# A change to a kernel

A Trainium2 kernel in Tile for eight cores. Each change is traced through the code before it is run; then its result is given, and at the end why.

## The inputs

From the reference program:

~~~python
D_MODEL = 1024
BATCH = 1
SEQ = 256
DEPTH = 1
HEAD_DIM = 128
DN_HEADS = 4
DN_WIDTH = DN_HEADS * HEAD_DIM
DN_CONV = 4
DN_CHUNK = 64
MB_HEADS = 4
MB_WIDTH = MB_HEADS * HEAD_DIM
MB_BLOCK = 256
MB_TOPK = 3
MB_QCHUNK = 32
ROPE_THETA = 500000.0
ROPE_DIM = HEAD_DIM // 4
N_EXPERTS = 32
TOP_K = 4
D_FF = D_MODEL
SWIGLU_LIMIT = 7.0
SWIGLU_ALPHA = 1.702
MOE_ROWS = 256
NORM_EPS = 1e-6
IN_SPLITS = (DN_WIDTH, DN_WIDTH, DN_WIDTH, DN_WIDTH, DN_HEADS, DN_HEADS,
             MB_WIDTH, MB_WIDTH, MB_WIDTH, D_MODEL, D_MODEL)
IN_WIDTH = 4 * DN_WIDTH + 2 * DN_HEADS + 3 * MB_WIDTH + 2 * D_MODEL
kernel_name = 'hybrid_deltanet_moba_moe_block'
_drawn_inputs = setup_float32
def setup_float32(seed: int = 0) -> dict:
    key = jax.random.key(0)
    ks = jax.random.split(key, 24)
    f32 = jnp.float32
    L, D = DEPTH, D_MODEL
    def nrm(k, shape, fan_in):
        return jax.random.normal(k, shape, f32) * (fan_in ** -0.5)
    def gain(k, shape):
        return 1.0 + 0.05 * jax.random.normal(k, shape, f32)
    dt = jnp.exp(jax.random.uniform(ks[12], (L, DN_HEADS), f32, np.log(1e-3), np.log(1e-1)))
    return {
        'x': jax.random.normal(ks[0], (BATCH, SEQ, D), f32),
        'c': jax.random.normal(ks[1], (BATCH, D), f32),
        'w_ada': nrm(ks[2], (L, D, 6 * D), D),
        'b_ada': 0.02 * jax.random.normal(ks[3], (L, 6 * D), f32),
        'g_pre_mix': gain(ks[4], (L, D)),
        'g_post_mix': gain(ks[5], (L, D)),
        'g_pre_ffn': gain(ks[6], (L, D)),
        'g_post_ffn': gain(ks[7], (L, D)),
        'w_in': nrm(ks[8], (L, D, IN_WIDTH), D),
        'conv_w': nrm(ks[9], (L, DN_CONV, 3 * DN_WIDTH), DN_CONV),
        'a_log': jnp.log(jax.random.uniform(ks[10], (L, DN_HEADS), f32, 1.0, 16.0)),
        'dt_bias': dt + jnp.log(-jnp.expm1(-dt)),
        'g_dn_out': gain(ks[11], (L, HEAD_DIM)),
        'w_br_a': nrm(ks[13], (L, DN_WIDTH, D), DN_WIDTH),
        'w_br_b': nrm(ks[14], (L, MB_WIDTH, D), MB_WIDTH),
        'w_o': nrm(ks[15], (L, D, D), D),
        'w_router': nrm(ks[16], (L, D, N_EXPERTS), D),
        'b_router': 0.01 * jax.random.normal(ks[17], (L, N_EXPERTS), f32),
        'w_gu': nrm(ks[18], (L, N_EXPERTS, D, 2 * D_FF), D),
        'b_gu': 0.01 * jax.random.normal(ks[19], (L, N_EXPERTS, 2 * D_FF), f32),
        'w_down': nrm(ks[20], (L, N_EXPERTS, D_FF, D), D_FF),
        'b_down': 0.01 * jax.random.normal(ks[21], (L, N_EXPERTS, D), f32),
    }
def setup_float32(seed=0):
    import zlib
    import numpy as np
    out = dict(_drawn_inputs(seed))
    spreads = {}
    factors = {'b_gu': 8.0, 'b_down': 8.0}
    for name, (base, spread) in spreads.items():
        noise = np.random.default_rng([zlib.crc32(name.encode()), seed]).standard_normal(out[name].shape)
        drawn = base * np.exp(spread * noise) if base else spread * noise
        out[name] = __import__('jax').numpy.asarray(drawn.astype(out[name].dtype))
    for name, factor in factors.items():
        out[name] = (out[name] * factor).astype(out[name].dtype)
    return out
def setup_inputs():
    return {k: jnp.asarray(v).astype(jnp.bfloat16) for k, v in setup_float32(0).items()}
~~~

## The kernel

This version passes the check below. Parts that the changes do not touch are left out, as marked.

~~~python
import numpy as np
import ml_dtypes
from concourse import mybir, bass
ALL8 = ("core_a", "core_b", "hbm")
BF = mybir.dt.bfloat16
F32 = mybir.dt.float32
AF = mybir.ActivationFunctionType
OP = mybir.AluOpType
AX = mybir.AxisListType
NEG = -1.0e30
EPS = 1e-6
GROUPS = [list(range(8))]
def input_shard_spec():
    return {
        "w_ada": (None, None, ALL8),
        "a_log": (None, ("core_b", "hbm")),
        "dt_bias": (None, ("core_b", "hbm")),
        "w_br_a": (None, None, ALL8),
        "w_br_b": (None, None, ALL8),
        "w_o": (None, ALL8, None),
        "w_gu": (None, ALL8, None, None),
        "b_gu": (None, ALL8, None),
        "w_down": (None, ALL8, None, None),
    }
def _tables():
    p = np.arange(128)[:, None]
    f = np.arange(128)[None, :]
    f32 = np.zeros((128, 512), np.float32)
    f32[:, 0:128] = np.where(f >= p, 0.0, NEG)
    f32[:, 256:384] = np.where(f <= p, 0.0, NEG)
    f32[:, 384:512] = np.eye(128)
    bf = np.zeros((128, 128 * 9 + 32), np.float32)
    bf[:, 0:128] = np.eye(128)
    bf[:, 128:256] = f > p
    for n in range(7):
        s = 1 << n
        same = (p // (2 * s)) == (f // (2 * s))
        bf[:, 256 + n * 128:384 + n * 128] = same & (p % (2 * s) < s) & (f % (2 * s) >= s)
    bf[0:32, 1152:1184] = np.eye(32)
    half = 16
    inv = np.float32(500000.0) ** (-np.arange(half, dtype=np.float32) / np.float32(half))
    ang = np.arange(256, dtype=np.float32)[:, None] * inv[None, :].astype(np.float32)
    cos, sin = np.cos(ang).T, np.sin(ang).T
    rope = np.zeros((32, 512), np.float32)
    rope[0:16, 0:256] = cos
    rope[16:32, 0:256] = cos
    rope[0:16, 256:512] = -sin
    rope[16:32, 256:512] = sin
    return f32, bf.astype(ml_dtypes.bfloat16), rope
def kernel(tc, ins, outs):
    nc = tc.nc
    V, S, T, G = nc.vector, nc.scalar, nc.tensor, nc.gpsimd
# ... lines 53 to 55 left out
    roped = nc.inline_tensor(ropet, name="tabrope")
    pid_sp = nc.sync.partition_id()
    pid_v = nc.vector.partition_id()
    h_sp, t_sp = pid_sp & 3, pid_sp >> 2
    h_v, t_v = pid_v & 3, pid_v >> 2
    import contextlib
    ctx = contextlib.ExitStack()
    with ctx:
        cp = ctx.enter_context(tc.sbuf_pool(name="const", bufs=1))
        wp = ctx.enter_context(tc.sbuf_pool(name="wstream", bufs=2))
        idb = cp.tile([128, 1184], BF, name="idb")
        S.dma_start(out=idb[:], in_=bfd[:, :])
        ident = idb[:, 0:128]
        vecs = cp.tile([88, 128], BF, name="vecs")
        S.dma_start(out=vecs[80:88, :], in_=ins["c"][0].rearrange("(k p) -> k p", p=128))
        S.dma_start(out=vecs[0:48, :], in_=ins["b_ada"][0].rearrange("(k p) -> k p", p=128))
        for i, nm in enumerate(["g_pre_mix", "g_post_mix", "g_pre_ffn", "g_post_ffn"]):
            S.dma_start(out=vecs[48 + 8 * i:56 + 8 * i, :], in_=ins[nm][0].rearrange("(k p) -> k p", p=128))
        es1 = contextlib.ExitStack()
        xp = es1.enter_context(tc.sbuf_pool(name="xp", bufs=1))
        xt = xp.tile([128, 2, 1024], BF, name="xt")
        nc.sync.dma_start(out=xt[:], in_=ins["x"][0].rearrange("(t p) d -> p t d", p=128))
        wada = xp.tile([128, 8, 768], BF, name="wada")
        nc.sync.dma_start(out=wada[:], in_=ins["w_ada"][0].rearrange("(k p) f -> p k f", p=128))
        w_in = ins["w_in"][0].rearrange("(k p) f -> p k f", p=128)
        wi = cp.tile([128, 8, 768], BF, name="wi")
        for j in range(4):
            off = t_sp * (2056 if j < 3 else 1544) + h_sp * 128 + j * 512
            off = nc.s_assert_within(off, 0, 5512)
            nc.sync.dma_start(out=wi[:, :, j * 128:(j + 1) * 128], in_=w_in[:, :, bass.ds(off, 128)])
        wab = cp.tile([128, 8, 8], BF, name="wab")
        S.dma_start(out=wab[:], in_=w_in[:, :, 2048:2056])
        for j in range(2):
            off = nc.s_assert_within(pid_sp * 128 + (3592 + 1024 * j), 0, 5512)
            nc.sync.dma_start(out=wi[:, :, 512 + j * 128:640 + j * 128], in_=w_in[:, :, bass.ds(off, 128)])
        cw12 = cp.tile([12, 128], BF, name="cw12")
        cwd = ins["conv_w"][0].rearrange("k (s f) -> k s f", s=3)
        for s_ in range(3):
            nc.sync.dma_start(out=cw12[s_ * 4:(s_ + 1) * 4, :], in_=cwd[:, s_, bass.ds(h_sp * 128, 128)])
        al = cp.tile([1, 2], BF, name="al")
        S.dma_start(out=al[:, 0:1], in_=ins["a_log"][:, :])
        S.dma_start(out=al[:, 1:2], in_=ins["dt_bias"][:, :])
        gdn = cp.tile([1, 128], BF, name="gdn")
        S.dma_start(out=gdn[:], in_=ins["g_dn_out"][:, :])
        rope = cp.tile([32, 512], F32, name="rope")
        nc.sync.dma_start(out=rope[:], in_=roped[:, :])
        tf = cp.tile([128, 512], F32, name="tf")
        nc.sync.dma_start(out=tf[:], in_=f32d[:, :])
        identf = tf[:, 384:512]
        wbr = cp.tile([128, 8, 128], BF, name="wbr")
        nc.sync.dma_start(out=wbr[:, 0:4, :], in_=ins["w_br_a"][0].rearrange("(k p) f -> p k f", p=128))
        nc.sync.dma_start(out=wbr[:, 4:8, :], in_=ins["w_br_b"][0].rearrange("(k p) f -> p k f", p=128))
        wo = cp.tile([128, 1024], BF, name="wo")
        nc.sync.dma_start(out=wo[:], in_=ins["w_o"][0])
        wr = cp.tile([128, 8, 32], BF, name="wr")
        S.dma_start(out=wr[:], in_=ins["w_router"][0].rearrange("(k p) f -> p k f", p=128))
        br = cp.tile([1, 32], BF, name="br")
        S.dma_start(out=br[:], in_=ins["b_router"][:, :])
        bgu = cp.tile([64, 128], BF, name="bgu")
        S.dma_start(out=bgu[:], in_=ins["b_gu"][0].rearrange("e (m p) -> (e m) p", p=128))
        bdn = cp.tile([32, 1024], BF, name="bdn")
        S.dma_start(out=bdn[:], in_=ins["b_down"][0])
        onesb = cp.tile([128, 128], BF, name="onesb")
        V.memset(onesb[:], 1.0)
        onesf = cp.tile([128, 256], F32, name="onesf")
        V.memset(onesf[:], 1.0)
        epst = cp.tile([128, 2], F32, name="epst")
        V.memset(epst[:, 0:1], EPS)
        V.memset(epst[:, 1:2], 4 * EPS)
        mhalf = cp.tile([128, 2], F32, name="mhalf")
        V.memset(mhalf[:], -0.5)
        modall = cp.tile([128, 48], F32, name="modall")
        vT = cp.tile([128, 88], F32, name="vT")
        hT = cp.tile([128, 8, 256], BF, name="hT")
        xnT = cp.tile([128, 8, 256], F32, name="xnT")
        xT = cp.tile([128, 8, 256], BF, name="xT")
        bguT = cp.tile([128, 64], F32, name="bguT")
        with tc.psum_pool(name="ps1", bufs=1) as ps, tc.sbuf_pool(name="s1", bufs=1) as sp:
            pT = ps.tile([128, 88], BF, name="pT")
            T.transpose(pT[:], vecs[:], ident[0:88, 0:88])
            V.tensor_copy(vT[:], pT[:])
            th = sp.tile([128, 8], F32, name="th")
            S.activation(th[:], vT[:, 80:88], AF.Tanh, scale=0.5)
            sc = sp.tile([128, 8], F32, name="sc")
            V.scalar_tensor_tensor(sc[:], th[:], 1.0, vT[:, 80:88], OP.add, OP.mult)
            sc2 = sp.tile([128, 8, 2], BF, name="sc2")
            V.tensor_scalar(sc2[:, :, 0], sc[:], 0.5, None, OP.mult)
            V.scalar_tensor_tensor(sc2[:, :, 1], sc[:], 0.5, sc2[:, :, 0], OP.mult, OP.subtract)
            pm = ps.tile([128, 6, 2], F32, name="pm")
# ... lines 145 to 147 left out
            msnd = sp.tile([128, 6], F32, name="msnd")
            V.tensor_reduce(msnd[:], pm[:], AX.X, OP.add)
            mrec = sp.tile([128, 8, 6], F32, name="mrec")
            with tc.collective(replica_groups=GROUPS, shared_outs=[mrec[:]], sems=1) as cc:
                (recv,) = cc.sems
                inc = cc.remote_dma_broadcast_einops(mrec[:], msnd[:], remote_sem=recv, repeat="R p f -> S p R f")
                cc.wait_inc(recv, inc, acquire=[mrec[:]])
            V.tensor_tensor(modall[:], mrec[:].rearrange("p r f -> p (r f)"), vT[:, 0:48], OP.add)
            sq = sp.tile([128, 1024], BF, name="sq")
            ss = sp.tile([128, 2], F32, name="ss")
# ... lines 158 to 160 left out
            rs = sp.tile([128, 2], F32, name="rs")
            G.tensor_tensor(rs[:], ss[:], mhalf[:], OP.pow)
            prow = ps.tile([128, 256], F32, name="prow")
            for t in range(2):
                dg = sp.tile([128, 128], F32, name=f"dg{t}")
                V.tensor_scalar(dg[:], ident, rs[:, t:t + 1], None, OP.mult)
                T.matmul(prow[:, t * 128:(t + 1) * 128], onesf[:, 0:128], dg[:], start=True, stop=True)
            rrow = sp.tile([128, 256], F32, name="rrow")
            V.tensor_copy(rrow[:], prow[:])
            for t in range(2):
                px = ps.tile([128, 8, 128], BF, name=f"px{t}")
# ... lines 172 to 176 left out
            pb = ps.tile([128, 64], BF, name="pb")
# ... lines 178 to 181 left out
        gsm = cp.tile([128, 8], F32, name="gsm")
        V.scalar_tensor_tensor(gsm[:], mod(1), 1.0, vT[:, 48:56], OP.add, OP.mult)
        ggm = cp.tile([128, 8], F32, name="ggm")
        V.tensor_tensor(ggm[:], mod(2), vT[:, 56:64], OP.mult)
        gsf = cp.tile([128, 8], F32, name="gsf")
        V.scalar_tensor_tensor(gsf[:], mod(4), 1.0, vT[:, 64:72], OP.add, OP.mult)
        ggf = cp.tile([128, 8], F32, name="ggf")
# ... lines 189 to 191 left out
        xown = cp.tile([128, 8, 32], F32, name="xown")
        V.tensor_copy(xown[:], xT[:, :, bass.ds(pid_v * 32, 32)])
        oall = cp.tile([128, 8, 256], BF, name="oall")
        tg = cp.tile([128, 2, 256], F32, name="tg")
        with tc.sbuf_pool(name="s2", bufs=1) as sp:
            raw = sp.tile([128, 4, 256], F32, name="raw")
            rawb = sp.tile([128, 256], BF, name="rawb")
            brow = sp.tile([128, 256], F32, name="brow")
            arow = sp.tile([128, 256], F32, name="arow")
            cw = sp.tile([128, 12], F32, name="cw")
            alb = sp.tile([128, 2], F32, name="alb")
            gdc = sp.tile([128, 1], F32, name="gdc")
            pqs = sp.tile([32, 2, 256], F32, name="pqs")
            wp2 = sp.tile([128, 8, 2, 32], BF, name="wp2")
# ... lines 206 to 208 left out
            wab2 = sp.tile([128, 8, 2, 128], BF, name="wab2")
            for j in range(2):
                V.tensor_copy(wab2[:, :, j, :], wab[:, :, bass.ds(h_v + 4 * j, 1)].to_broadcast([128, 8, 128]))
            with tc.psum_pool(name="ps2", bufs=1) as ps:
                pc = ps.tile([128, 16], BF, name="pc")
                T.transpose(pc[:, 0:12], cw12[:], ident[0:12, 0:12])
                V.tensor_copy(cw[:], pc[:, 0:12])
                pal = ps.tile([128, 4], F32, name="pal")
# ... lines 217 to 220 left out
                pqk = ps.tile([128, 2, 256], F32, name="pqk")
                pvz = ps.tile([128, 2, 256], F32, name="pvz")
                pgt = ps.tile([128, 2, 256], F32, name="pgt")
                pab = ps.tile([128, 2, 256], F32, name="pab")
                pro = ps.tile([32, 2, 256], F32, name="pro")
# ... lines 226 to 243 left out
            both = sp.tile([128, 2, 256], BF, name="both")
            with tc.psum_pool(name="psm", bufs=1) as ps:
                qkb = sp.tile([128, 2, 256], BF, name="qkb")
                G.tensor_copy(qkb[32:64], raw[32:64, 0:2, :])
                G.tensor_copy(qkb[64:128], raw[64:128, 0:2, :])
                r1 = sp.tile([32, 2, 256], F32, name="r1")
# ... lines 250 to 252 left out
                pvt = ps.tile([128, 2, 128], BF, name="pvt")
                for t in range(2):
                    T.transpose(pvt[:, t, :], rawb[:, t * 128:(t + 1) * 128], ident)
                vtok = sp.tile([128, 2, 128], BF, name="vtok")
                V.tensor_copy(vtok[:], pvt[:])
                plg = ps.tile([128, 384], F32, name="plg")
                T.matmul(plg[:, 0:128], qkb[:, 0, 0:128], qkb[:, 1, 0:128], start=True, stop=True)
                T.matmul(plg[:, 128:384], qkb[:, 0, 128:256], qkb[:, 1, :], start=True, stop=True)
                lg = sp.tile([128, 384], F32, name="lg")
# ... lines 262 to 265 left out
                nm = sp.tile([128, 2], F32, name="nm")
# ... lines 267 to 270 left out
                pe = sp.tile([128, 384], F32, name="pe")
                sm = sp.tile([128, 2], F32, name="sm")
# ... lines 273 to 275 left out
                pbn = sp.tile([128, 384], BF, name="pbn")
                V.tensor_scalar(pbn[:, 0:128], pe[:, 0:128], sm[:, 0:1], None, OP.mult)
                V.tensor_scalar(pbn[:, 128:384], pe[:, 128:384], sm[:, 1:2], None, OP.mult)
                ppt = ps.tile([128, 3, 128], BF, name="ppt")
                for i in range(3):
                    T.transpose(ppt[:, i, :], pbn[:, i * 128:(i + 1) * 128], ident)
                pTs = sp.tile([128, 3, 128], BF, name="pTs")
                V.tensor_copy(pTs[:], ppt[:])
                po = ps.tile([128, 256], F32, name="po")
# ... lines 285 to 288 left out
            with tc.psum_pool(name="psd", bufs=1) as ps:
                y = sp.tile([128, 3, 256], F32, name="ycv")
# ... lines 291 to 294 left out
                th = sp.tile([128, 3, 256], F32, name="thc")
                S.activation(th[:], y[:], AF.Tanh, scale=0.5)
                V.scalar_tensor_tensor(y[:], th[:], 1.0, y[:], OP.add, OP.mult)
                tb = sp.tile([128, 256], F32, name="tb")
                S.activation(tb[:], brow[:], AF.Tanh, scale=0.5)
                tz = sp.tile([128, 256], F32, name="tz")
                S.activation(tz[:], raw[:, 3, :], AF.Tanh, scale=0.5)
                sqb = sp.tile([128, 2, 256], BF, name="sqb")
                S.activation(sqb[:], y[:, 0:2, :], AF.Square)
                pss = ps.tile([128, 512], F32, name="pss")
                T.matmul(pss[:], onesb[:], sqb[:].rearrange("p a b -> p (a b)"), start=True, stop=True)
                rn = sp.tile([128, 512], F32, name="rn")
# ... lines 307 to 309 left out
                qn = sp.tile([128, 256], BF, name="qn")
                kn = sp.tile([128, 256], BF, name="kn")
                V.scalar_tensor_tensor(qn[:], y[:, 0, :], isc, rn[:, 0:256], OP.mult, OP.mult)
                V.tensor_tensor(kn[:], y[:, 1, :], rn[:, 256:512], OP.mult)
                vb = sp.tile([128, 256], BF, name="vb")
                V.tensor_copy(vb[:], y[:, 2, :])
                beta2 = sp.tile([128, 256], F32, name="beta2")
                V.tensor_scalar(beta2[:], tb[:], 1.0, None, OP.add)
                ax = sp.tile([128, 256], F32, name="ax")
                S.activation(ax[:], arow[:], AF.Abs, bias=alb[:, 1:2])
                S.activation(ax[:], ax[:], AF.Exp, scale=-1.0)
                ea = sp.tile([128, 1], F32, name="ea")
# ... lines 322 to 326 left out
                gc = sp.tile([128, 256], F32, name="gc")
                V.tensor_tensor_scan(gc[:], onesf[:], ax[:], 0.0, OP.mult, OP.add)
                pcol = ps.tile([128, 4], F32, name="pcol")
# ... lines 330 to 332 left out
                col = sp.tile([128, 4], F32, name="col")
                V.tensor_scalar(col[:, 0:2], pcol[:, 0:2], -1.0, None, OP.mult)
                V.tensor_scalar(col[:, 2:4], pcol[:, 2:4], 0.25, None, OP.mult)
                D = sp.tile([128, 384], F32, name="D")
# ... lines 337 to 340 left out
                pS = ps.tile([128, 384], F32, name="pS")
                pQ = ps.tile([128, 384], F32, name="pQ")
# ... lines 343 to 345 left out
                QK = sp.tile([128, 384], BF, name="QK")
                V.tensor_tensor(QK[:], pQ[:], D[:], OP.mult)
                DB = sp.tile([128, 384], F32, name="DB")
                V.scalar_tensor_tensor(DB[:, 0:256], beta2[:], 0.5, D[:, 0:256], OP.mult, OP.mult)
                V.scalar_tensor_tensor(DB[:, 256:384], beta2[:, 128:256], 0.5, D[:, 256:384], OP.mult, OP.mult)
                LT = sp.tile([128, 384], BF, name="LT")
                V.tensor_tensor(LT[:], pS[:], DB[:], OP.mult)
                X = sp.tile([128, 2, 128], BF, name="X")
                XT = sp.tile([128, 2, 128], BF, name="XT")
                CT = sp.tile([128, 7, 2, 128], BF, name="CT")
# ... lines 356 to 361 left out
                pXt = ps.tile([128, 2, 128], BF, name="pXt")
# ... lines 363 to 365 left out
                T1 = sp.tile([128, 2, 128], BF, name="T1")
                for n in range(1, 7):
                    pt = ps.tile([128, 2, 128], F32, name="pt")
# ... lines 369 to 371 left out
                    pdT = ps.tile([128, 2, 128], F32, name="pdT")
                    for t in range(2):
                        T.matmul(pdT[:, t, :], T1[:, t, :], XT[:, t, :], start=True, stop=True)
                    if n < 6:
                        pd = ps.tile([128, 2, 128], F32, name="pd")
# ... lines 377 to 380 left out
            with tc.psum_pool(name="pse", bufs=1) as ps:
                pv = ps.tile([128, 2, 128], BF, name="pv")
                for t in range(2):
                    T.transpose(pv[:, t, :], vb[:, t * 128:(t + 1) * 128], ident)
                bV = sp.tile([128, 2, 128], BF, name="bV")
                for t in range(2):
                    V.tensor_scalar(bV[:, t, :], pv[:, t, :], col[:, 2 + t:3 + t], None, OP.mult)
                u = sp.tile([128, 2, 128], BF, name="u")
                pu = ps.tile([128, 2, 128], F32, name="pu")
                T.matmul(pu[:, 0, :], XT[:, 0, :], bV[:, 0, :], start=True, stop=True)
                V.tensor_copy(u[:, 0, :], pu[:, 0, :])
                pr = ps.tile([128, 128], F32, name="pr")
                T.matmul(pr[:], LT[:, 128:256], u[:, 0, :], start=True, stop=True)
                r2 = sp.tile([128, 128], BF, name="r2")
                V.tensor_tensor(r2[:], bV[:, 1, :], pr[:], OP.subtract)
                pu2 = ps.tile([128, 128], F32, name="pu2")
                T.matmul(pu2[:], XT[:, 1, :], r2[:], start=True, stop=True)
                V.tensor_copy(u[:, 1, :], pu2[:])
                pO = ps.tile([128, 2, 128], F32, name="pO")
                T.matmul(pO[:, 0, :], QK[:, 0:128], u[:, 0, :], start=True, stop=True)
                T.matmul(pO[:, 1, :], QK[:, 128:256], u[:, 0, :], start=True, stop=False)
                T.matmul(pO[:, 1, :], QK[:, 256:384], u[:, 1, :], start=False, stop=True)
                so = sp.tile([128, 2], F32, name="so")
                junk = sp.tile([128, 128], F32, name="junk")
                for t in range(2):
                    S.activation(junk[:], pO[:, t, :], AF.Square, accum_out=so[:, t:t + 1])
                S.activation(so[:], so[:], AF.Ln, bias=epst[:, 0:1], scale=1.0 / 128)
                S.activation(so[:], so[:], AF.Exp, scale=-0.5)
                on = sp.tile([128, 2, 128], BF, name="on")
                for t in range(2):
                    V.tensor_scalar(on[:, t, :], pO[:, t, :], so[:, t:t + 1], None, OP.mult)
                V.scalar_tensor_tensor(tz[:], tz[:], 1.0, raw[:, 3, :], OP.add, OP.mult)
                pot = ps.tile([128, 256], BF, name="pot")
                for t in range(2):
                    T.transpose(pot[:, t * 128:(t + 1) * 128], on[:, t, :], ident)
                V.scalar_tensor_tensor(both[:, 0, :], pot[:], gdc[:], tz[:], OP.mult, OP.mult)
            osnd = sp.tile([128, 256], BF, name="osnd")
            V.tensor_copy(osnd[:], both[:, bass.ds(nc.s_assert_within(t_v, 0, 1), 1), :].rearrange("p a b -> p (a b)"))
            with tc.collective(replica_groups=GROUPS, shared_outs=[oall[:]], sems=1) as cc:
                (recv,) = cc.sems
                inc = cc.remote_dma_broadcast_einops(oall[:], osnd[:], remote_sem=recv, repeat="R p f -> S p R f")
                cc.wait_inc(recv, inc, acquire=[oall[:]])
        x2 = cp.tile([128, 8, 32], F32, name="x2")
        hall = cp.tile([128, 8, 288], BF, name="hall")
        wTo = cp.tile([32, 32], BF, name="wTo")
        wrow = cp.tile([128, 4, 256], F32, name="wrow")
        def norm_rows(ps, sp, y, eps, nm):
            sqn = sp.tile([128, 8, 32], BF, name="sqn" + nm)
            S.activation(sqn[:], y, AF.Square)
            pn = ps.tile([128, 32], F32, name="pn" + nm)
            for k in range(8):
                T.matmul(pn[:], onesb[:], sqn[:, k, :], start=(k == 0), stop=(k == 7))
            rr = sp.tile([128, 32], F32, name="rr" + nm)
            S.activation(rr[:], pn[:], AF.Ln, bias=epst[:, eps:eps + 1], scale=1.0 / 1024)
            S.activation(rr[:], rr[:], AF.Exp, scale=-0.5)
            return rr[:, None, :].to_broadcast([128, 8, 32])
        def bc(v):
            return v[:, :, None].to_broadcast([128, 8, 32])
        with tc.sbuf_pool(name="s3", bufs=1) as sp, tc.psum_pool(name="ps3", bufs=1) as ps:
            py = ps.tile([128, 2, 256], F32, name="py")
# ... lines 441 to 443 left out
            mg = sp.tile([128, 2, 256], F32, name="mg")
            V.scalar_tensor_tensor(mg[:], tg[:], 1.0, py[:], OP.add, OP.mult)
            mgb = sp.tile([128, 256], BF, name="mgb")
            V.tensor_tensor(mgb[:], mg[:, 0, :], mg[:, 1, :], OP.add)
            ysnd = sp.tile([128, 8, 8, 32], BF, name="ysnd")
            for i in range(4):
                pw = ps.tile([128, 2, 8, 32], F32, name="pw", bufs=2)
                for jj in range(2):
                    T.matmul(pw[:, jj], wo[:, (2 * i + jj) * 128:(2 * i + jj + 1) * 128], mgb[:], start=True, stop=True)
                dst = ysnd[:, :, 2 * i:2 * i + 2, :].rearrange("p s k t -> p k s t")
                if i % 2:
# ... lines 455 to 457 left out
            yrec = sp.tile([128, 8, 256], BF, name="yrec")
# ... lines 459 to 462 left out
            pY = ps.tile([128, 8, 32], F32, name="pY")
# ... lines 464 to 470 left out
            h2 = sp.tile([128, 8, 32], F32, name="h2")
# ... lines 472 to 474 left out
            hsnd = sp.tile([128, 288], BF, name="hsnd")
            V.memset(hsnd[:, 256:288], 0.0)
            V.tensor_copy(hsnd[:, 0:256], h2[:].rearrange("p k t -> p (k t)"))
            wrf = sp.tile([128, 8, 32], F32, name="wrf")
            V.tensor_copy(wrf[:], wr[:])
            plg = ps.tile([32, 32], F32, name="plg2")
            for k in range(8):
                T.matmul(plg[:], h2[:, k, :], wrf[:, k, :], start=(k == 0), stop=False)
            brf = sp.tile([1, 32], F32, name="brf")
            V.tensor_copy(brf[:], br[:])
            T.matmul(plg[:], onesf[0:1, 0:32], brf[:], start=False, stop=True)
            lgr = sp.tile([32, 32], F32, name="lgr")
            V.tensor_copy(lgr[:], plg[:])
            mx = sp.tile([32, 8], F32, name="mx")
            V.max(mx[:], lgr[:])
            nmx = sp.tile([32, 1], F32, name="nmx")
            V.tensor_scalar(nmx[:], mx[:, 0:1], -1.0, None, OP.mult)
            ex = sp.tile([32, 32], F32, name="ex")
            S.activation(ex[:], lgr[:], AF.Exp, bias=nmx[:])
            exm = sp.tile([32, 32], F32, name="exm")
            sme = sp.tile([32, 1], F32, name="sme")
            V.scalar_tensor_tensor(exm[:], lgr[:], mx[:, 3:4], ex[:], OP.is_ge, OP.mult, accum_out=sme[:])
            V.reciprocal(sme[:], sme[:])
            Wb = sp.tile([32, 32], BF, name="Wb")
            V.tensor_scalar(Wb[:], exm[:], sme[:], None, OP.mult)
            pwt = ps.tile([32, 32], BF, name="pwt")
            T.transpose(pwt[:], Wb[:], ident[0:32, 0:32])
            V.tensor_copy(wTo[:], pwt[:])
            V.tensor_copy(hsnd[0:32, 256:288], wTo[:])
            with tc.collective(replica_groups=GROUPS, shared_outs=[hall[:]], sems=1) as cc:
                (recv,) = cc.sems
                inc = cc.remote_dma_broadcast_einops(hall[:], hsnd[:], remote_sem=recv, repeat="R p f -> S p R f")
                cc.wait_inc(recv, inc, acquire=[hall[:]])
            sel = sp.tile([32, 4, 128], BF, name="sel")
            V.tensor_copy(sel[:], idb[0:32, bass.ds(pid_v * 4 + 1152, 4)][:, :, None].to_broadcast([32, 4, 128]))
            for e in range(4):
                pwr = ps.tile([128, 256], F32, name="pw", bufs=2)
                T.matmul(pwr[:].rearrange("p (r t) -> p r t", r=8), sel[:, e, :], hall[0:32, :, 256:288], start=True, stop=True)
                V.tensor_scalar(wrow[:, e, :], pwr[:], 0.5, None, OP.mult)
        yrec2 = cp.tile([128, 8, 256], BF, name="yrec2")
        with tc.sbuf_pool(name="s4", bufs=2) as sp:
            ysnd2 = cp.tile([128, 8, 8, 32], BF, name="ysnd2")
            with tc.psum_pool(name="psy", bufs=1) as psy, tc.psum_pool(name="psg", bufs=2) as psg:
                yacc = psy.tile([128, 8, 256], F32, name="yacc")
                for e in range(4):
                    wgu = wp.tile([128, 8, 2048], BF, name="wgu")
                    for q in range(4):
                        nc.sync.dma_start(out=wgu[:, 2 * q:2 * q + 2, :], in_=ins["w_gu"][0, e].rearrange("(k p) f -> p k f", p=128)[:, 2 * q:2 * q + 2, :])
                    wdn = wp.tile([128, 8, 1024], BF, name="wdn", bufs=1)
                    for q in range(2):
                        nc.sync.dma_start(out=wdn[:, 4 * q:4 * q + 4, :], in_=ins["w_down"][0, e].rearrange("(k p) f -> p k f", p=128)[:, 4 * q:4 * q + 4, :])
                    act = sp.tile([128, 8, 256], BF, name="act")
                    for f in range(8):
                        pg = psg.tile([128, 2, 256], F32, name="pg")
                        for j in range(2):
                            for k in range(8):
                                T.matmul(pg[:, j, :].rearrange("p (r t) -> p r t", r=8), wgu[:, k, j * 1024 + f * 128:j * 1024 + (f + 1) * 128], hall[:, :, k * 32:(k + 1) * 32], start=(k == 0), stop=(k == 7))
                        gt = sp.tile([128, 256], F32, name="gt")
                        V.tensor_scalar(gt[:], pg[:, 0, :], bguT[:, e * 16 + f:e * 16 + f + 1], 7.0, OP.add, OP.min)
                        up = sp.tile([128, 256], F32, name="up")
                        V.tensor_scalar(up[:], pg[:, 1, :], bguT[:, e * 16 + 8 + f:e * 16 + 9 + f], 7.0, OP.add, OP.min)
                        V.tensor_scalar(up[:], up[:], -7.0, 1.0, OP.max, OP.add)
                        sg = sp.tile([128, 256], F32, name="sg")
                        S.activation(sg[:], gt[:], AF.Tanh, scale=0.851)
                        V.scalar_tensor_tensor(gt[:], sg[:], 1.0, gt[:], OP.add, OP.mult)
                        G.tensor_tensor(up[:], up[:], wrow[:, e, :], OP.mult)
                        V.tensor_tensor(act[:, f, :], gt[:], up[:], OP.mult)
                    for dt in range(8):
                        for f in range(8):
                            T.matmul(yacc[:, dt, :], wdn[:, f, dt * 128:(dt + 1) * 128], act[:, f, :], start=(e == 0 and f == 0 and dt % 2 == 0), stop=(e == 3 and f == 7), skip_group_check=True)
                for i in range(4):
                    dst = ysnd2[:, :, 2 * i:2 * i + 2, :].rearrange("p s k t -> p k s t")
                    src = yacc[:, 2 * i:2 * i + 2, :].rearrange("p k (s t) -> p k s t", s=8)
                    if i % 2:
                        S.copy(dst, src)
                    else:
                        V.tensor_copy(dst, src)
            with tc.collective(replica_groups=GROUPS, shared_outs=[yrec2[:]], sems=1) as cc:
                (recv,) = cc.sems
                inc = cc.remote_dma_broadcast_einops(yrec2[:], ysnd2[:].rearrange("p s k t -> p (s k t)"), remote_sem=recv, rearrange="R p (S f) -> S p R f")
                cc.wait_inc(recv, inc, acquire=[yrec2[:]])
            with tc.psum_pool(name="ps5", bufs=1) as ps, tc.sbuf_pool(name="s5", bufs=1) as sp5:
                pY = ps.tile([128, 8, 32], F32, name="pY5")
                for r in range(8):
                    T.matmul(pY[:].rearrange("p k t -> p (k t)"), ident, yrec2[:, r, :], start=(r == 0), stop=False, skip_group_check=True)
                for dt in range(8):
                    T.matmul(pY[:, dt, :], bdn[:, dt * 128:(dt + 1) * 128], wTo[:], start=False, stop=(dt == 7), skip_group_check=True)
                rr = norm_rows(ps, sp5, pY[:], 0, "c")
                xo = sp5.tile([128, 8, 32], F32, name="xo")
                V.tensor_tensor(xo[:], pY[:], rr, OP.mult)
                V.tensor_tensor(xo[:], xo[:], bc(ggf), OP.mult)
                xob = sp5.tile([128, 8, 32], BF, name="xob")
                V.tensor_tensor(xob[:], xo[:], x2[:], OP.add)
                pot = ps.tile([32, 1024], BF, name="pot5")
                for k in range(8):
                    T.transpose(pot[:, k * 128:(k + 1) * 128], xob[:, k, :], ident)
                fs = sp5.tile([32, 1024], BF, name="fs")
                V.tensor_copy(fs[:, 0:512], pot[:, 0:512])
                S.copy(fs[:, 512:1024], pot[:, 512:1024])
                fa = sp5.tile([32, 8, 1024], BF, name="fa")
                with tc.collective(replica_groups=GROUPS, shared_outs=[fa[:]], sems=1) as cc:
                    (recv,) = cc.sems
                    inc = cc.remote_dma_broadcast_einops(fa[:], fs[:], remote_sem=recv, repeat="R p f -> S p R f")
                    cc.wait_inc(recv, inc, acquire=[fa[:]])
                nc.scalar.dma_start(out=outs[0][0].rearrange("(r p) d -> p r d", r=8), in_=fa[:])
~~~

## The check

Each version is built for the chip and then run in the instruction-level simulator with its race detector on. The run must end, and the outputs must be finite and agree with the reference within bounds. A version can fail by a data race, a semaphore race, a deadlock, NaN or inf, wrong values, a read of memory that it has not written, or a refusal by the build. The simulator fills memory that was never written with NaN and refuses most reads of bytes that still belong to an earlier tile. Tile gives a tile its slot at its first write; tiles of one tag take their slots in the order in which the code first writes them, while other ready work may be reordered; a deadlock over slots is found when the kernel is built. The race detector takes semaphore waits and drains, with what follows from them, as order. Queue order serves between TensorE's matmuls and transposes, except in the row-tile case below; on another engine it does not order a compute instruction's write after an earlier compute instruction's read, whatever the distance. It also counts as data races, when nothing orders them, two engines on one PSUM bank and 32-partition quadrant, reads included; two matmuls from different row tiles of one tiling mode into one bank and quadrant; and two Pool instructions in which different Q7 cores both read or both write the same 16 partitions, the cores being counted from each operand's start partition. A wait on an engine's compute instruction covers its earlier compute instructions. Most reads of SBUF or PSUM bytes last written under another tensor's name are refused, padding included.

## Change 1, to the kernel above

~~~diff
--- before.py
+++ after.py
@@ -29,7 +29,8 @@
     f32[:, 0:128] = np.where(f >= p, 0.0, NEG)
     f32[:, 256:384] = np.where(f <= p, 0.0, NEG)
     f32[:, 384:512] = np.eye(128)
-    bf = np.zeros((128, 128 * 9 + 32), np.float32)
+    bf = np.zeros((128, 128 * 9 + 32 + 256), np.float32)
+    bf[:, 1184:1440] = np.arange(256)[None, :]
     bf[:, 0:128] = np.eye(128)
     bf[:, 128:256] = f > p
     for n in range(7):
@@ -62,11 +63,13 @@
     ctx = contextlib.ExitStack()
     with ctx:
         cp = ctx.enter_context(tc.sbuf_pool(name="const", bufs=1))
-        wp = ctx.enter_context(tc.sbuf_pool(name="wstream", bufs=2))
-        idb = cp.tile([128, 1184], BF, name="idb")
+        wp = ctx.enter_context(tc.sbuf_pool(name="wstream", bufs=1))
+        esA = contextlib.ExitStack()
+        ap_ = esA.enter_context(tc.sbuf_pool(name="early", bufs=1))
+        idb = cp.tile([128, 1440], BF, name="idb")
         S.dma_start(out=idb[:], in_=bfd[:, :])
         ident = idb[:, 0:128]
-        vecs = cp.tile([88, 128], BF, name="vecs")
+        vecs = ap_.tile([88, 128], BF, name="vecs")
         S.dma_start(out=vecs[80:88, :], in_=ins["c"][0].rearrange("(k p) -> k p", p=128))
         S.dma_start(out=vecs[0:48, :], in_=ins["b_ada"][0].rearrange("(k p) -> k p", p=128))
         for i, nm in enumerate(["g_pre_mix", "g_post_mix", "g_pre_ffn", "g_post_ffn"]):
@@ -78,26 +81,26 @@
         wada = xp.tile([128, 8, 768], BF, name="wada")
         nc.sync.dma_start(out=wada[:], in_=ins["w_ada"][0].rearrange("(k p) f -> p k f", p=128))
         w_in = ins["w_in"][0].rearrange("(k p) f -> p k f", p=128)
-        wi = cp.tile([128, 8, 768], BF, name="wi")
+        wi = ap_.tile([128, 8, 768], BF, name="wi")
         for j in range(4):
             off = t_sp * (2056 if j < 3 else 1544) + h_sp * 128 + j * 512
             off = nc.s_assert_within(off, 0, 5512)
             nc.sync.dma_start(out=wi[:, :, j * 128:(j + 1) * 128], in_=w_in[:, :, bass.ds(off, 128)])
-        wab = cp.tile([128, 8, 8], BF, name="wab")
+        wab = ap_.tile([128, 8, 8], BF, name="wab")
         S.dma_start(out=wab[:], in_=w_in[:, :, 2048:2056])
         for j in range(2):
             off = nc.s_assert_within(pid_sp * 128 + (3592 + 1024 * j), 0, 5512)
             nc.sync.dma_start(out=wi[:, :, 512 + j * 128:640 + j * 128], in_=w_in[:, :, bass.ds(off, 128)])
-        cw12 = cp.tile([12, 128], BF, name="cw12")
+        cw12 = ap_.tile([12, 128], BF, name="cw12")
         cwd = ins["conv_w"][0].rearrange("k (s f) -> k s f", s=3)
         for s_ in range(3):
             nc.sync.dma_start(out=cw12[s_ * 4:(s_ + 1) * 4, :], in_=cwd[:, s_, bass.ds(h_sp * 128, 128)])
-        al = cp.tile([1, 2], BF, name="al")
+        al = ap_.tile([1, 2], BF, name="al")
         S.dma_start(out=al[:, 0:1], in_=ins["a_log"][:, :])
         S.dma_start(out=al[:, 1:2], in_=ins["dt_bias"][:, :])
-        gdn = cp.tile([1, 128], BF, name="gdn")
+        gdn = ap_.tile([1, 128], BF, name="gdn")
         S.dma_start(out=gdn[:], in_=ins["g_dn_out"][:, :])
-        rope = cp.tile([32, 512], F32, name="rope")
+        rope = ap_.tile([32, 512], F32, name="rope")
         nc.sync.dma_start(out=rope[:], in_=roped[:, :])
         tf = cp.tile([128, 512], F32, name="tf")
         nc.sync.dma_start(out=tf[:], in_=f32d[:, :])
@@ -111,10 +114,22 @@
         S.dma_start(out=wr[:], in_=ins["w_router"][0].rearrange("(k p) f -> p k f", p=128))
         br = cp.tile([1, 32], BF, name="br")
         S.dma_start(out=br[:], in_=ins["b_router"][:, :])
-        bgu = cp.tile([64, 128], BF, name="bgu")
+        bgu = ap_.tile([64, 128], BF, name="bgu")
         S.dma_start(out=bgu[:], in_=ins["b_gu"][0].rearrange("e (m p) -> (e m) p", p=128))
         bdn = cp.tile([32, 1024], BF, name="bdn")
         S.dma_start(out=bdn[:], in_=ins["b_down"][0])
+        wgu, wdn = [None] * 4, [None] * 4
+        def load_gu(e, pool, tag):
+            wgu[e] = pool.tile([128, 8, 2048], BF, name=f"wgu{e}", tag=tag)
+            for q in range(8):
+                nc.sync.dma_start(out=wgu[e][:, q:q + 1, :], in_=ins["w_gu"][0, e].rearrange("(k p) f -> p k f", p=128)[:, q:q + 1, :])
+        def load_dn(e, pool, tag):
+            wdn[e] = pool.tile([128, 8, 1024], BF, name=f"wdn{e}", tag=tag)
+            for q in range(4):
+                nc.sync.dma_start(out=wdn[e][:, 2 * q:2 * q + 2, :], in_=ins["w_down"][0, e].rearrange("(k p) f -> p k f", p=128)[:, 2 * q:2 * q + 2, :])
+        load_gu(0, wp, "gA")
+        load_dn(0, wp, "dA")
+        load_gu(1, wp, "gB")
         onesb = cp.tile([128, 128], BF, name="onesb")
         V.memset(onesb[:], 1.0)
         onesf = cp.tile([128, 256], F32, name="onesf")
@@ -126,9 +141,9 @@
         V.memset(mhalf[:], -0.5)
         modall = cp.tile([128, 48], F32, name="modall")
         vT = cp.tile([128, 88], F32, name="vT")
-        hT = cp.tile([128, 8, 256], BF, name="hT")
-        xnT = cp.tile([128, 8, 256], F32, name="xnT")
-        xT = cp.tile([128, 8, 256], BF, name="xT")
+        hT = ap_.tile([128, 8, 256], BF, name="hT")
+        xnT = ap_.tile([128, 8, 256], F32, name="xnT")
+        xT = ap_.tile([128, 8, 256], BF, name="xT")
         bguT = cp.tile([128, 64], F32, name="bguT")
         with tc.psum_pool(name="ps1", bufs=1) as ps, tc.sbuf_pool(name="s1", bufs=1) as sp:
             pT = ps.tile([128, 88], BF, name="pT")
@@ -420,10 +435,18 @@
                 (recv,) = cc.sems
                 inc = cc.remote_dma_broadcast_einops(oall[:], osnd[:], remote_sem=recv, repeat="R p f -> S p R f")
                 cc.wait_inc(recv, inc, acquire=[oall[:]])
+        esA.close()
+        wq = ctx.enter_context(tc.sbuf_pool(name="wstream2", bufs=1, reuse_waits="tile"))
+        load_dn(1, wq, "dB")
+        load_gu(2, wq, "gC")
+        load_dn(2, wq, "dC")
+        htok = cp.tile([128, 2, 1024], BF, name="htok")
+        wtk = cp.tile([128, 2, 4], F32, name="wtk")
+        posm = cp.tile([128, 2, 4], F32, name="posm")
+        cnti = cp.tile([1, 4], mybir.dt.int32, name="cnti")
         x2 = cp.tile([128, 8, 32], F32, name="x2")
         hall = cp.tile([128, 8, 288], BF, name="hall")
         wTo = cp.tile([32, 32], BF, name="wTo")
-        wrow = cp.tile([128, 4, 256], F32, name="wrow")
         def norm_rows(ps, sp, y, eps, nm):
             sqn = sp.tile([128, 8, 32], BF, name="sqn" + nm)
             S.activation(sqn[:], y, AF.Square)
@@ -505,46 +528,103 @@
                 (recv,) = cc.sems
                 inc = cc.remote_dma_broadcast_einops(hall[:], hsnd[:], remote_sem=recv, repeat="R p f -> S p R f")
                 cc.wait_inc(recv, inc, acquire=[hall[:]])
-            sel = sp.tile([32, 4, 128], BF, name="sel")
-            V.tensor_copy(sel[:], idb[0:32, bass.ds(pid_v * 4 + 1152, 4)][:, :, None].to_broadcast([32, 4, 128]))
-            for e in range(4):
-                pwr = ps.tile([128, 256], F32, name="pw", bufs=2)
-                T.matmul(pwr[:].rearrange("p (r t) -> p r t", r=8), sel[:, e, :], hall[0:32, :, 256:288], start=True, stop=True)
-                V.tensor_scalar(wrow[:, e, :], pwr[:], 0.5, None, OP.mult)
+            sel = sp.tile([32, 4], BF, name="sel")
+            V.tensor_copy(sel[:], idb[0:32, bass.ds(pid_v * 4 + 1152, 4)])
+            pwk = ps.tile([128, 2, 4], F32, name="pna")
+            hv = hall[:]
+            for t in range(2):
+                T.matmul(pwk[:, t, :], hall[0:32, 4 * t:4 * t + 4, 256:288], sel[:], start=True, stop=True)
+            V.tensor_copy(wtk[:], pwk[:])
+            mk = sp.tile([128, 2, 4], BF, name="mk")
+            V.tensor_scalar(mk[:], wtk[:], 0.0, None, OP.is_gt)
+            stri = idb[:, 128:256]
+            ppos = ps.tile([128, 3, 4], F32, name="pnb")
+            T.matmul(ppos[:, 0, :], stri, mk[:, 0, :], start=True, stop=True)
+            T.matmul(ppos[:, 1, :], stri, mk[:, 1, :], start=True, stop=False)
+            T.matmul(ppos[:, 1, :], onesb[:], mk[:, 0, :], start=False, stop=True)
+            T.matmul(ppos[:, 2, :], onesb[:], mk[:, 0, :], start=True, stop=False)
+            T.matmul(ppos[:, 2, :], onesb[:], mk[:, 1, :], start=False, stop=True)
+            V.tensor_copy(cnti[:], ppos[0:1, 2, :])
+            V.scalar_tensor_tensor(posm[:], ppos[:, 0:2, :], 1.0, mk[:], OP.add, OP.mult)
+            V.tensor_scalar(posm[:], posm[:], -1.0, None, OP.add)
+            for t in range(2):
+                ph = ps.tile([128, 8, 128], BF, name="pw", bufs=2)
+                for k in range(8):
+                    T.transpose(ph[:, k, :], hall[:, 4 * t:4 * t + 4, k * 32:(k + 1) * 32], ident)
+                phf = ph[:].rearrange("p k d -> p (k d)")
+                V.tensor_copy(htok[:, t, 0:512], phf[:, 0:512])
+                S.copy(htok[:, t, 512:1024], phf[:, 512:1024])
+            S.preload_act_table_set("exp_and_others")
         yrec2 = cp.tile([128, 8, 256], BF, name="yrec2")
+        iota = idb[:, 1184:1440]
+        cnts = [nc.values_load(cnti[:, e:e + 1], min_val=0, max_val=256, skip_runtime_bounds_check_because="a count of 256 tokens is within 0..256") for e in range(4)]
         with tc.sbuf_pool(name="s4", bufs=2) as sp:
             ysnd2 = cp.tile([128, 8, 8, 32], BF, name="ysnd2")
             with tc.psum_pool(name="psy", bufs=1) as psy, tc.psum_pool(name="psg", bufs=2) as psg:
-                yacc = psy.tile([128, 8, 256], F32, name="yacc")
+                yacc = [psy.tile([128, 2, 256], F32, name=f"yacc{i}") for i in range(4)]
+                def block(e, b):
+                    oh = sp.tile([128, 2, 64], BF, name="oh")
+                    ohw = sp.tile([128, 2, 2, 64], BF, name="ohw")
+                    it = iota[:, b * 64:(b + 1) * 64]
+                    for t in range(2):
+                        V.tensor_scalar(oh[:, t, :], it, posm[:, t, e:e + 1], None, OP.is_equal)
+                        V.tensor_scalar(ohw[:, t], it[:, None, :].to_broadcast([128, 2, 64]), posm[:, t, e:e + 1], wtk[:, t, e:e + 1], OP.is_equal, OP.mult)
+                    px = psg.tile([128, 8, 64], F32, name="mm")
+                    for k in range(8):
+                        for t in range(2):
+                            T.matmul(px[:, k, :], htok[:, t, k * 128:(k + 1) * 128], oh[:, t, :], start=(t == 0), stop=(t == 1))
+                    xg = sp.tile([128, 8, 64], BF, name="xg")
+                    V.tensor_copy(xg[:, 0:4, :], px[:, 0:4, :])
+                    S.copy(xg[:, 4:8, :], px[:, 4:8, :])
+                    pp = psg.tile([128, 256], BF, name="pp", tag="mm")
+                    for t in range(2):
+                        T.transpose(pp[:, t * 128:(t + 1) * 128], ohw[:, t].rearrange("p a b -> p (a b)"), ident)
+                    Pw = sp.tile([128, 256], BF, name="Pw")
+                    S.copy(Pw[:], pp[:])
+                    act = sp.tile([128, 8, 64], BF, name="act")
+                    for hf in range(2):
+                        pg = psg.tile([128, 2, 4, 64], F32, name="pg")
+                        for f in range(4):
+                            for j in range(2):
+                                c0 = j * 1024 + (hf * 4 + f) * 128
+                                for k in range(8):
+                                    T.matmul(pg[:, j, f, :], wgu[e][:, k, c0:c0 + 128], xg[:, k, :], start=(k == 0), stop=(k == 7))
+                        gu = sp.tile([128, 2, 4, 64], F32, name="gu")
+                        bias = bguT[:, e * 16:(e + 1) * 16].rearrange("p (j f) -> p j f", j=2)[:, :, hf * 4:hf * 4 + 4]
+                        for j in range(2):
+                            V.tensor_tensor(gu[:, j], pg[:, j], bias[:, j, :, None].to_broadcast([128, 4, 64]), OP.add)
+                        gt = sp.tile([128, 4, 64], F32, name="gt")
+                        V.tensor_scalar(gt[:], gu[:, 0], 7.0, None, OP.min)
+                        sg = sp.tile([128, 4, 64], F32, name="sg")
+                        S.activation(sg[:], gt[:], AF.Tanh, scale=0.851)
+                        up = sp.tile([128, 4, 64], F32, name="up")
+                        G.tensor_scalar(up[:], gu[:, 1], 7.0, -7.0, OP.min, OP.max)
+                        V.scalar_tensor_tensor(sg[:], sg[:], 1.0, gt[:], OP.add, OP.mult)
+                        V.scalar_tensor_tensor(act[:, hf * 4:hf * 4 + 4, :], up[:], 1.0, sg[:], OP.add, OP.mult)
+                    pd = psg.tile([128, 512], F32, name="pd", tag="mm")
+                    for f in range(8):
+                        for c in range(2):
+                            T.matmul(pd[64 * c:64 * c + 64, :], act[:, f, :], wdn[e][:, f, c * 512:(c + 1) * 512], start=(f == 0), stop=(f == 7))
+                    ysb = sp.tile([128, 512], BF, name="ysb")
+                    S.mul(ysb[:], pd[:], 0.5)
+                    for dt in range(4):
+                        for c in range(2):
+                            T.matmul(yacc[2 * c + dt // 2][:, dt % 2, :], ysb[64 * c:64 * c + 64, dt * 128:(dt + 1) * 128], Pw[64 * c:64 * c + 64, :],
+                                     start=(e == 0 and b == 0 and dt % 2 == 0), stop=True, skip_group_check=True)
                 for e in range(4):
-                    wgu = wp.tile([128, 8, 2048], BF, name="wgu")
-                    for q in range(4):
-                        nc.sync.dma_start(out=wgu[:, 2 * q:2 * q + 2, :], in_=ins["w_gu"][0, e].rearrange("(k p) f -> p k f", p=128)[:, 2 * q:2 * q + 2, :])
-                    wdn = wp.tile([128, 8, 1024], BF, name="wdn", bufs=1)
-                    for q in range(2):
-                        nc.sync.dma_start(out=wdn[:, 4 * q:4 * q + 4, :], in_=ins["w_down"][0, e].rearrange("(k p) f -> p k f", p=128)[:, 4 * q:4 * q + 4, :])
-                    act = sp.tile([128, 8, 256], BF, name="act")
-                    for f in range(8):
-                        pg = psg.tile([128, 2, 256], F32, name="pg")
-                        for j in range(2):
-                            for k in range(8):
-                                T.matmul(pg[:, j, :].rearrange("p (r t) -> p r t", r=8), wgu[:, k, j * 1024 + f * 128:j * 1024 + (f + 1) * 128], hall[:, :, k * 32:(k + 1) * 32], start=(k == 0), stop=(k == 7))
-                        gt = sp.tile([128, 256], F32, name="gt")
-                        V.tensor_scalar(gt[:], pg[:, 0, :], bguT[:, e * 16 + f:e * 16 + f + 1], 7.0, OP.add, OP.min)
-                        up = sp.tile([128, 256], F32, name="up")
-                        V.tensor_scalar(up[:], pg[:, 1, :], bguT[:, e * 16 + 8 + f:e * 16 + 9 + f], 7.0, OP.add, OP.min)
-                        V.tensor_scalar(up[:], up[:], -7.0, 1.0, OP.max, OP.add)
-                        sg = sp.tile([128, 256], F32, name="sg")
-                        S.activation(sg[:], gt[:], AF.Tanh, scale=0.851)
-                        V.scalar_tensor_tensor(gt[:], sg[:], 1.0, gt[:], OP.add, OP.mult)
-                        G.tensor_tensor(up[:], up[:], wrow[:, e, :], OP.mult)
-                        V.tensor_tensor(act[:, f, :], gt[:], up[:], OP.mult)
-                    for dt in range(8):
-                        for f in range(8):
-                            T.matmul(yacc[:, dt, :], wdn[:, f, dt * 128:(dt + 1) * 128], act[:, f, :], start=(e == 0 and f == 0 and dt % 2 == 0), stop=(e == 3 and f == 7), skip_group_check=True)
+                    block(e, 0)
+                    with tc.If(cnts[e] > 64):
+                        block(e, 1)
+                        with tc.If(cnts[e] > 128):
+                            block(e, 2)
+                            with tc.If(cnts[e] > 192):
+                                block(e, 3)
+                    if e == 0:
+                        load_gu(3, wp, "gA")
+                        load_dn(3, wp, "dA")
                 for i in range(4):
                     dst = ysnd2[:, :, 2 * i:2 * i + 2, :].rearrange("p s k t -> p k s t")
-                    src = yacc[:, 2 * i:2 * i + 2, :].rearrange("p k (s t) -> p k s t", s=8)
+                    src = yacc[i][:].rearrange("p k (s t) -> p k s t", s=8)
                     if i % 2:
                         S.copy(dst, src)
                     else:
~~~

### Trace

1. Hunks in order.
 - `_tables`: `bf` grows to 1440 columns; columns 1184..1439 hold 0..255.
 - Pools: `wstream` goes from bufs=2 to bufs=1; a new pool `early` (`ap_`) takes `vecs`, `wi`, `wab`, `cw12`, `al`, `gdn`, `rope`, `bgu`, `hT`, `xnT`, `xT`; `idb` is [128,1440].
 - Loads: `load_gu`/`load_dn` with tags gA, dA, gB, issued early.
 - After the second exchange: `esA.close()`, pool `wstream2` with dB, gC, dC; new `htok`, `wtk`, `posm`, `cnti`; `wrow` is gone.
 - Router tail: `sel` shrinks, `pwk` (tag pna), `ppos` (tag pnb), `ph` (tag pw), a table preload.
 - Experts: register counts, `block(e, b)` under nested `tc.If`, four `yacc` banks, tags mm and pg, pool s4 with ten tile names.
 - Evacuation reads `yacc[i]`.

2. Tables and positions. `stri = idb[:, 128:256]` is f > p, so `T.matmul(ppos[:, 0, :], stri, mk[:, 0, :])` counts selected tokens before each token. The second half adds `onesb` times `mk[:, 0, :]`. `posm` is (pos+1)*mk−1, which is −1 for unselected tokens. Iota values up to 255 are exact in bf16, so `OP.is_equal` is exact. `cnti` gets an exact sum of at most 256. Three groups share the `ppos` bank, but each is finished before the next `start=True`; clearing bits leaves the data. This closes.

3. Token order. `hall[:, 4 * t:4 * t + 4, k * 32:(k + 1) * 32]` has free sizes 4×32 = 128, ranks outer, so `htok[:, t]` row i is token 128t+i. `hall[0:32, 4t:4t+4, 256:288]` gives the same order for `wtk`. Both are multi-dimension stationary operands; the SBUF page of the Trainium skill makes later dims plain element steps, so the chip has room for them. Whether the builder's shape check takes them is not shown.

4. PSUM of ps3: py 1, pw 2, pY 1, plg2 1, pwt 1 give six banks; pna and pnb add two, for eight if the omitted `norm_rows` calls use "a" and "b". `ph` is 8*128*2 = 2048 B, one bank.

5. PSUM of the experts. `yacc0..3` are 2*256*4 = 2048 B each, four banks; mm and pg have two slots each, four banks; total eight. `px` and `pd` are 2048 B; `pp` is 512 B. The total fits exactly.

6. Do row tiles collide in `yacc`? For c=0 the stationary is `ysb[0:64]` and the bank index is 0 or 1; for c=1 it is `ysb[64:128]` with index 2 or 3. dt=0: banks 0 and 2; dt=1: the same banks, second half; dt=3: banks 1 and 3. Each bank sees one row tile only, in every block. `start` holds only at e=0, b=0, dt even, so the second half finds clear bits and overwrites. Later blocks add. This closes.

7. `pd[64 * c:64 * c + 64, :]` uses column tiles over different quadrants of one bank. The `first_mm` clear is per bank × quadrant, as the PSUM page of the Trainium skill states, so c=1's start leaves c=0's partial alone. `px[:, 0:4]` on V and `px[:, 4:8]` on S share a bank and all quadrants; Tile orders same-bank pairs of two engines within a tile, so no collision follows.

8. Arithmetic. `gu` is bias plus product; `gt` is min 7; `up` is clamped on G from SBUF, which is legal there; (tanh+1)*gt*(up+1), then `S.mul(ysb[:], pd[:], 0.5)`; the weight is in `ohw`, repeated twice so that `Pw[64:128]` repeats `Pw[0:64]`. Column blocks 4c+dt map to `yacc[2c + dt // 2]`, which is what the evacuation reads. Counts 1..64 run one block, up to 256 run four. With a count of 0 block 0 adds zeros. This closes.

9. Slots. gA is written for e=0 and again for e=3 after expert 0's blocks; the load of `wgu[3]` waits on readers that precede it in code. No cycle appears. `wq` tiles are fully written by DMA before their readers, and `early` names are not read after `esA.close()` in the printed lines.

10. SBUF growth is large, so bytes per partition are added. The SBUF page of the Trainium skill leaves 224 − 16, about 208 KiB.
 - cp: idb 2880, tf 2048, wbr 2048, wo 2048, wr 512, br 64, bdn 2048, onesb 256, onesf 1024, epst and mhalf 64, modall 192, vT 352, bguT 256, four gains 128, xown 1024, oall 4096, tg 2048, x2 1024, hall 4608, wTo 64, htok 4096, wtk/posm/cnti 96, yrec2 4096, ysnd2 4096: 39,168.
 - wp: 32768+16384+32768 = 81,920. wq: 16384+32768+16384 = 65,536.
 Running sum: 186,624.

11. Mixing phase: 39,168 + 81,920 + early (wi 12288, hT 4096, xnT 8192, xT 4096, rope 2048, rest about 1,180, about 31,900) + s2 at about 51,700 = about 204,700. This fits with `xp` closed; that close is in omitted lines. Router phase: 186,624 plus s3 at roughly 17,000 fits too.

12. Expert phase, s4 with bufs=2: oh 256, ohw 512, xg 1024, Pw 512, act 1024, gu 2048, gt, sg, up 1024 each, ysb 1024: 9,472, doubled 18,944. Sum 205,568. It fits, about 7,300 B free.

13. Does s5 fit on top? `with tc.psum_pool(name="ps5", bufs=1) as ps, tc.sbuf_pool(name="s5", bufs=1) as sp5:` is still inside `with tc.sbuf_pool(name="s4", bufs=2) as sp:`, and `wp` and `wq` live on `ctx` to the end. s5 holds sqnc 512, rrc 128, xo 1024, xob 512, fs 2048 and `fa = sp5.tile([32, 8, 1024], BF, name="fa")` at 16,384; a 32-partition tile still takes its bytes on all 128. That is 20,608. The total is 226,176, over 212,992 by 13,184.

14. Test against the passing code: its cp is about 70,460, wp 2*32768+16384 = 81,920, s4 14,336, s5 20,608, total about 187,300, which fits. The added 65,536 of `wq` against about 31,300 saved in cp makes the difference. Only without the 16 KiB descriptor scratch (229,376 B) would 226,176 fit. The exact limit of this build is not printed.

15. Weighing. Banks, row tiles, index maps and slots close. The riskiest access, the two row tiles into `yacc`, is closed by `yacc[2 * c + dt // 2]`. The one fault found is space: with s4, s5, `wp` and `wq` open together the sum exceeds usable SBUF by about 13 KiB on every schedule, met before any run. The forecast is a refusal by the build, with the doubt resting on the scratch reservation.

Verdict before the run: the build refuses it (chance of passing: 38 in 100).

### Result

The version was refused by the build.

~~~text
AssertionError: matmul: the stationary operand (lhsT) lowers to [[2304, 32], [288, 4], [1, 32]], which must be a [K, M] pattern with exactly one free dimension (got 3 dims including the partition dim); slice or rearrange lhsT so its free dims merge (the compiler back end: "RHS AP can only have one free dimension")
~~~

## Trying a fix

The message refuses a stationary operand of 32 partitions with free dims [288, 4] and [1, 32]. `hall` has rows of 8*288 = 2304 elements, so this is `hall[0:32, 4 * t:4 * t + 4, 256:288]` in the `pwk` matmul: four ranks, 288 apart, 32 tokens each. 32 is not 288, so the dims cannot merge. Step 3 left this shape check open. The change set it off by making `hall` stationary; the old code used it only as the moving operand. The same slip stands in `T.transpose(ph[:, k, :], hall[:, 4 * t:4 * t + 4, ...], ident)`, since a transpose also loads its data as the stationary operand. A repair can supply 128 adjacent elements in token order. Repacking on VectorE before both uses does it and leaves the exchange's layout and the token order as they are.

~~~diff
--- before.py
+++ after.py
@@ -532,7 +532,8 @@
             V.tensor_copy(sel[:], idb[0:32, bass.ds(pid_v * 4 + 1152, 4)])
             pwk = ps.tile([128, 2, 4], F32, name="pna")
-            hv = hall[:]
+            hw = sp.tile([32, 8, 32], BF, name="hw")
+            V.tensor_copy(hw[:], hall[0:32, :, 256:288])
             for t in range(2):
-                T.matmul(pwk[:, t, :], hall[0:32, 4 * t:4 * t + 4, 256:288], sel[:], start=True, stop=True)
+                T.matmul(pwk[:, t, :], hw[:, 4 * t:4 * t + 4, :].rearrange("p r t -> p (r t)"), sel[:], start=True, stop=True)
             V.tensor_copy(wtk[:], pwk[:])
             mk = sp.tile([128, 2, 4], BF, name="mk")
@@ -549,7 +550,9 @@
             V.tensor_scalar(posm[:], posm[:], -1.0, None, OP.add)
             for t in range(2):
+                hk = sp.tile([128, 8, 4, 32], BF, name="hk")
+                V.tensor_copy(hk[:], hall[:, 4 * t:4 * t + 4, 0:256].rearrange("p r (k t) -> p k r t", k=8))
                 ph = ps.tile([128, 8, 128], BF, name="pw", bufs=2)
                 for k in range(8):
-                    T.transpose(ph[:, k, :], hall[:, 4 * t:4 * t + 4, k * 32:(k + 1) * 32], ident)
+                    T.transpose(ph[:, k, :], hk[:, k, :, :].rearrange("p r t -> p (r t)"), ident)
                 phf = ph[:].rearrange("p k d -> p (k d)")
                 V.tensor_copy(htok[:, t, 0:512], phf[:, 0:512])
~~~

`hw` and `hk` give each stationary operand one dense run of 128, rank outer and token inner, so the positions, weights and `htok` rows keep their order. The new tiles add 512 + 2048 bytes to s3 only, where the estimate stays under about 208 KiB. The main risk is the total that step 13 counts with s4 and s5 open together, 226,176, which the first refusal would have hidden. This patch leaves it untouched, and it weighs more than the repacking. Chance of passing: 40 in 100.

The patched version was refused by the build.

~~~text
ValueError: Not enough space for pool "s5" with 20.125 kb per partition, max_allocated=0 in MemoryType.SB. There was 7.09375 kb per partition left
Pool allocated at kernel.py:639
~~~

### A second try, on top of the first

The first fault is gone and one that it hid now shows: building reached the pool s5. The message gives s5's need as 20.125 KiB, which is the 20,608 bytes of step 13, and 7.09375 KiB or 7,264 bytes as left. Of about 212,800 bytes about 205,600 are thus taken, in line with step 12's sum. The change's `wq` pool of 65,536 bytes made that overlap too dear. A repair has to supply 13,344 bytes at this point. Closing s4 before the `yrec2` exchange returns 9,472 * 2 = 18,944 bytes from the top of the stack. It keeps every weight load and both buffers of the expert loop, which smaller pools would not.

~~~diff
--- before.py
+++ after.py
@@ -562,5 +562,6 @@
         iota = idb[:, 1184:1440]
         cnts = [nc.values_load(cnti[:, e:e + 1], min_val=0, max_val=256, skip_runtime_bounds_check_because="a count of 256 tokens is within 0..256") for e in range(4)]
-        with tc.sbuf_pool(name="s4", bufs=2) as sp:
+        with contextlib.ExitStack() as es4:
+            sp = es4.enter_context(tc.sbuf_pool(name="s4", bufs=2))
             ysnd2 = cp.tile([128, 8, 8, 32], BF, name="ysnd2")
             with tc.psum_pool(name="psy", bufs=1) as psy, tc.psum_pool(name="psg", bufs=2) as psg:
@@ -633,4 +634,5 @@
                     else:
                         V.tensor_copy(dst, src)
+            es4.close()
             with tc.collective(replica_groups=GROUPS, shared_outs=[yrec2[:]], sems=1) as cc:
                 (recv,) = cc.sems
~~~

With s4 closed, 7,264 + 18,944 = 26,208 bytes are free and s5 takes 20,608, so 5,600 remain. s5 now reuses s4's bytes; each of its tiles is written in full before it is read. `fa` is written by peers, but each sends only after the `yrec2` exchange, which needs every core's finished experts. What stays open is what only a run shows: the nested `tc.If` blocks, the detector's view of them and the numbers. Chance of passing: 57 in 100.

The patched version passed the check.

The run confirms the repacking, the space for s5, that the nested `tc.If` blocks build, and the values, in the simulator and not on a chip. The token counts are not printed, so which of the inner blocks ran is not shown. The first try asked for "128 adjacent elements", which is more than the rule: one free dimension with a constant step would also be a [K, M] pattern. The patch cures both faults. It gives up little: two kinds of VectorE copy are added, one `hk` buffer serves both halves, and s5 must wait for s4's bytes. Giving s4 one buffer instead would free 9,472 bytes, too few for the missing 13,344. Whether the transposes alone would be refused was not run.

## Why change 1 failed

Outside DoubleRow, the stationary operand of a matmul must be a [K, M] pattern with one free dimension; the rule comes from the first message. Two dimensions of more than one element merge only if the outer step equals the inner step times the inner count. The code before the change met it: the stationary operand there was `sel[:, e, :]`, one run of 128.

The second rule is that pools open together must fit in a partition. Before the change they did, since no `wq` lay beneath s4 and s5.

On a chip. The build refuses this version, so no program exists and nothing reaches a chip.

The trace in hindsight. The forecast was right, and the fault it rested on is real, but it came second. The first refusal was over the stationary operand, which step 3 had left open with "Whether the builder's shape check takes them is not shown". Step 3's inference "so the chip has room for them" is drawn from operands in general; the message quotes a narrower rule of the compiler back end for this one.

Step 15 weighs only space, the one fault it had found, and does not take up the point that step 3 left open: the shape was a second fault, met earlier in the build. Its "met before any run" holds.

Steps 12 and 13 are borne out by the second message: s5's size agrees exactly, and the shortfall is 13,344 bytes against the 13,184 of step 13. That also settles the doubt of step 14: the build does keep the scratch reservation. Steps 4 and 11 rested on left-out lines. Steps 2, 5, 6 and 8 agree with the pass of the patched version.

To carry over. When a change moves a sliced tensor from the moving to the stationary operand of a matmul, or into a transpose, write out its step and count pairs and check that the free dimensions merge into one. When a refusal comes from another fault than the one forecast, keep the forecast fault on the list: the build stops at the first, and the sum of the open pools still has to fit.
